# Transformer block: two gated FFNs around a convolution and gated-attention mixer

A Trainium2 kernel in Tile, and a series of changes to it. Each change is traced through the code, then its result is given.

The kernel holds the activations transposed as eight [128, 512] blocks `x[k]` and runs a feed-forward part, a mixer and a second feed-forward part, each inside its own `phase` of buffer pools. `Weights` walks the list `STEPS`: it loads weight units through the sync queue, casts each to a float32r high part on ScalarE, and forms the remainder on VectorE. TensorE then adds three products of high and low parts into PSUM, in six "mm" banks and two "aux" banks. Most large products use a seven-product scheme named by `SEQ`, whose weight sums come from accumulating DMAs on the GpSimd queue and one VectorE add. The framework derives the waits from the accesses to each tile, and a tile of a tag gets its slot at its first write.

## The inputs

The reference program's inputs, by name, type and shape:

~~~text
x: float32 [1, 512, 1024]
norm_ffn1_g: float32 [1, 1024]
ffn1_w_gu: float32 [1, 1024, 5632]
ffn1_w_down: float32 [1, 2816, 1024]
norm_mix_g: float32 [1, 1024]
w_in: float32 [1, 1024, 8208]
conv_w: float32 [1, 3, 1024]
gate_w_up: float32 [1, 16, 512]
gate_b: float32 [1, 512]
gla_norm_g: float32 [1, 1024]
w_out_conv: float32 [1, 1024, 1024]
w_out_gla: float32 [1, 1024, 1024]
w_o: float32 [1, 1024, 1024]
norm_ffn2_g: float32 [1, 1024]
ffn2_w_gu: float32 [1, 1024, 5632]
ffn2_w_down: float32 [1, 2816, 1024]
final_norm_g: float32 [1024]
~~~

## The kernel

This version passes the check below. Parts that the changes do not touch are left out, as marked.

~~~python
from contextlib import ExitStack
import concourse.bass as bass
import concourse.tile as tile
from concourse import mybir
from concourse.masks import make_identity
from concourse._compat import with_exitstack
F32 = mybir.dt.float32
F32R = mybir.dt.float32r
I32 = mybir.dt.int32
AF = mybir.ActivationFunctionType
ALU = mybir.AluOpType
ENG = mybir.EngineType
P = 128
S = 512
D = 1024
KD = D // P
DFF = 2816
KF = DFF // P
HEADS = 4
DK = 128
DV = 256
RANK = 16
CH = 64
NCH = S // CH
NTB = S // P
EPS = 1e-6
TAU = 16.0
CB, CC, CU, QO, KO, VO = 0, 1024, 2048, 3072, 3584, 4096
GL, RO, GA, GB = 5120, 5136, 6160, 7184
V_G1, V_GM, V_G2, V_GLA, V_CONV, V_GB = 0, 8, 16, 24, 32, 56
NVEC = 60
WARM = 10
ODD_FILL = 272
TAIL = 4
def k_parts(kt):
    return [(k0, min(8, kt - k0)) for k0 in range(0, kt, 8)]
def single(mat, kt, col):
    return [(mat, k0, nk, (col,), P) for k0, nk in k_parts(kt)]
def group(mat, kt, cols, slow=False):
    parts = [(0, 1), (1, 1)] if slow else [(0, 2)]
    parts += [(k0, 2) for k0 in range(2, kt, 2)]
    return [(mat, k0, nk, tuple(cols), P) for k0, nk in parts]
def full(mat, kt):
    return [(mat, k, 1, (0,), 1024) for k in range(kt)]
def unit_cols(u):
    return u[2] * len(u[3]) * u[4]
HW = 256
def order(firsts):
    seq = []
    n = len(firsts)
    for i, s in enumerate(firsts):
        if i == 0:
            seq += [(s, "m1"), (s, "p2")]
        seq += [(s, "q6"), (s, "p5"), (s, "q7")]
        if i + 1 < n:
            t = firsts[i + 1]
            seq += [(t, "m1"), (s, "p4")]
            seq += [(t, "p2"), (s, "p3")] if i + 2 < n else [(s, "p3")]
        else:
            seq += [(s, "p2"), (s, "p4"), (s, "p3")]
    return seq
PLAIN1, PLAIN2 = 4, 4
PLAN = []
STEPS = []
ENDS = []
def units(us):
    for u in us:
        STEPS.append((len(PLAN), None))
        PLAN.append(u)
def sets(mat, pairs):
    firsts = []
    for cols in pairs:
        firsts.append(len(PLAN))
        PLAN.extend((mat, 4 * j, 4, (c,), HW) for c in cols for j in range(2))
    STEPS.extend(order(firsts))
MSETS = [("ga", 0), ("gb", 0), ("ga", 1), ("conv", 0), ("gb", 1), ("conv", 1), ("conv", 2),
         ("conv", 3), ("cb", 0), ("cb", 1), ("r", 0), ("r", 1)]
WIDE = 2
SEQ = ("m1", "p5", "q6", "p2", "q7", "p3", "p4")
def wide_sets(mat, n=1, col=0):
    for w in range(n):
        subs = []
        for u in range(2):
            subs.append(len(PLAN))
            PLAN.extend((mat, 8 * w + 4 * j + 2 * u, 2, (col + 512 * c,), 512)
                        for c in range(2) for j in range(2))
        for p in SEQ:
            STEPS.extend((n, p) for n in subs)
def ffn_plan(up, down, plain, slow):
    units(group(up, KD, (0, DFF, P, DFF + P), slow))
    for f in range(2, plain):
        units(single(up, KD, f * P))
        units(single(up, KD, DFF + f * P))
    sets(up, [(s * HW, DFF + s * HW) for s in range(plain // 2, KF // 2)])
    wide_sets(down, WIDE)
    units(full(down, KF)[8 * WIDE :])
    ENDS.append(len(STEPS))
def mixer_plan():
    units(group("w_in", KD, (QO, KO, QO + P, KO + P)))
# ... lines 100 to 103 left out
    base = {"ga": GA, "gb": GB, "cb": CB, "r": RO}
    sets("w_in", [(CC + i * HW, CU + i * HW) if n == "conv" else
                  (base[n] + 2 * i * HW, base[n] + (2 * i + 1) * HW) for n, i in MSETS])
    for d in range(KD):
# ... lines 108 to 116 left out
def offset(n):
    return sum(P * unit_cols(u) for u in PLAN[:n])
@with_exitstack
def block_kernel(ctx: ExitStack, tc: tile.TileContext, xT, vecs, gf, gup, wgl, wts, out):
    nc = tc.nc
    front = ctx.enter_context(tc.tile_pool(name="front", bufs=1))
    keep = ctx.enter_context(tc.tile_pool(name="keep", bufs=1))
    ps = ctx.enter_context(tc.tile_pool(name="ps", bufs=6, space=bass.MemoryType.PSUM))
    pa = ctx.enter_context(tc.tile_pool(name="pa", bufs=2, space=bass.MemoryType.PSUM))
    cnt = [0]
    pools = {}
    def phase(odd, **bufs):
        stack = ExitStack()
        for n, b in bufs.items():
            pools[n] = stack.enter_context(
                tc.tile_pool(name=n if n != "small" else odd, bufs=b, reuse_waits="tile"))
        return stack
    def tile_of(pool, shape, dtype=F32):
        cnt[0] += 1
        return pools[pool].tile(shape, dtype, tag=pool, name=f"{pool}{cnt[0]}")
    def T(dtype=F32):
        return tile_of("tp", [P, S], dtype)
    def MM():
        cnt[0] += 1
        return ps.tile([P, S], F32, tag="mm", name=f"mm{cnt[0]}")
    def AUX():
        cnt[0] += 1
        return pa.tile([P, S], F32, tag="aux", name=f"aux{cnt[0]}")
    ones = front.tile([P, P], F32, tag="ones", name="ones")
    fill = front.tile([P, 24], F32, tag="fill", name="fill")
    nc.gpsimd.memset(fill, 0.0)
    nc.gpsimd.memset(ones, 1.0)
    warm = AUX()
    for i in range(WARM):
        nc.tensor.matmul(warm[:, :P], ones, ones, start=True, stop=True)
    warm_act = front.tile([P, 1], F32, tag="warm_act", name="warm_act")
    nc.scalar.activation(warm_act, ones[:, 0:1], AF.Silu)
    vec = front.tile([P, NVEC], F32, tag="vec", name="vec")
    nc.scalar.dma_start(vec, vecs)
    dram = ctx.enter_context(tc.tile_pool(name="dram", bufs=1, space=bass.MemoryType.DRAM))
    def big(name):
        return keep.tile([P, KD, S], F32, tag="X", name=name)
    XS = [big("X")]
    x = [XS[0][:, k] for k in range(KD)]
    for n, b in (("wh", 3), ("wl", 3), ("op", 14)):
        pools[n] = ctx.enter_context(tc.tile_pool(name=n, bufs=b))
    acc_row = ctx.enter_context(tc.tile_pool(name="acc_row", bufs=1))
    class Weights:
        def __init__(self, ahead):
            self.ahead = ahead
            self.issued = 0
            self.taken = 0
            self.end = 0
            self.ready = []
            self.raw = {}
            self.loads = {}
            self.sums = {}
        def phase(self, early, first=6):
            self.early = early
            lo, self.end = self.end, [e for e in ENDS if e > self.end][0]
            for i in range(lo, self.end):
                n, p = STEPS[i]
                if p == "m1":
                    after = STEPS[i - 1][1] is not None and PLAN[STEPS[i - 1][0]][4] > HW
                    wait = PLAN[n][4] == HW and after
                    self.loads.setdefault(max(lo, i - (8 if wait else first)), []).append(n)
                    first = 6
                    self.sums.setdefault(max(lo + 3, i - 3), []).append(n)
            self.fetch(lo)
        def fetch(self, at):
            inside = at < self.end and STEPS[at][1] is not None
            for n, p in STEPS[at : min(at + (3 if inside else self.early), self.end)]:
                if p is None and n not in self.raw:
                    self.raw[n] = self.dma(n)
                elif p is not None and not inside:
                    break
        def dma(self, n):
            u = PLAN[n]
            w = unit_cols(u)
            o = offset(n)
            t = tile_of("f", [P, 1024])
            nc.sync.dma_start(t[:, :w], wts[o : o + P * w].rearrange("(p n) -> p n", p=P))
            return t
        def add(self, out_, a):
            nc.gpsimd.dma_start(out_, a, accum_op=ALU.add)
        def issue(self):
            at = self.issued
            self.fetch(at)
            for n in self.loads.get(at, ()):
                self.raw[n] = [self.dma(n + i) for i in range(4)] + [tile_of("f", [P, 1024])]
            for n in self.sums.get(at, ()):
                a11, a12, a21, a22, s3 = self.raw[n]
                nc.vector.tensor_tensor(out=s3, in0=a11, in1=a21, op=ALU.add)
                self.add(a21, a22)
            n, p = STEPS[at]
            w = unit_cols(PLAN[n])
            if p is None:
                raw = self.raw[n]
            else:
                a11, a12, a21, a22, s3 = self.raw[n]
                raw = {"m1": a11, "p2": a12, "q6": a11, "p5": a21, "q7": s3, "p4": a22,
                       "p3": a12}[p]
            late = at >= len(STEPS) - TAIL or ENDS[0] - TAIL <= at < ENDS[0] - 2
            h = tile_of("op" if late else "wh", [P, 1024], F32R)
            l = tile_of("op" if late else "wl", [P, 1024], F32R)
            self.cast = nc.scalar.copy(h[:, :w], raw[:, :w]).ins
            nc.vector.tensor_tensor(out=l[:, :w], in0=raw[:, :w], in1=h[:, :w].bitcast(F32),
                                    op=ALU.subtract)
            if p == "m1":
                self.add(a11, a21)
            if p == "p2":
                self.add(a12, a11)
            self.issued += 1
            self.ready.append((h, l))
        def take(self, unit=None):
            n, p = STEPS[self.taken]
            assert unit is None or PLAN[n] == unit, (PLAN[n], unit)
            while self.issued < self.end and self.issued <= self.taken + self.ahead:
                self.issue()
            self.taken += 1
            return self.ready.pop(0)
    W = Weights(2)
    ident = front.tile([P, P], F32, tag="ident", name="ident")
    make_identity(nc, ident)
    ones_r = front.tile([P, P], F32R, tag="ones_r", name="ones_r")
    nc.gpsimd.tensor_copy(ones_r, ones)
    def mm3(o, wh, wl, ah, al, first, last):
        nc.tensor.matmul(o, wh, ah, start=first, stop=False)
        nc.tensor.matmul(o, wh, al, start=False, stop=False)
        nc.tensor.matmul(o, wl, ah, start=False, stop=last)
    def mm_single(mat, kt, col, ah, al):
        o = MM()
        for u in single(mat, kt, col):
            h, l = W.take(u)
            for i in range(u[2]):
                k = u[1] + i
                mm3(o, h[:, i * P : (i + 1) * P], l[:, i * P : (i + 1) * P],
                    ah[k], al[k], k == 0, k == kt - 1)
        return o
    def mm_group(mat, kt, cols, ah, al, extra=None, slow=False):
        o = [MM() for _ in cols]
        n = len(cols)
        for u in group(mat, kt, cols, slow):
            h, l = W.take(u)
            for i in range(u[2]):
                k = u[1] + i
                for j, (w, a) in enumerate(((h, ah), (h, al), (l, ah))):
                    for c in range(n):
                        s = (i * n + c) * P
                        nc.tensor.matmul(o[c], w[:, s : s + P], a[k], start=k == 0 and j == 0,
                                         stop=k == kt - 1 and j == 2)
                if extra is not None:
                    extra(k)
        return o
    def split(v):
        h = T(F32R)
        l = T(F32R)
        nc.scalar.copy(h, v)
        nc.vector.tensor_tensor(out=l, in0=v, in1=h.bitcast(F32), op=ALU.subtract)
        return h, l
    def halves(dtype):
        t = tile_of("op", [P, 1024], dtype)
        return t[:, :S], t[:, S:]
    class Norm:
        def __init__(self, goff):
            self.goff = goff
            self.h, self.l = [], []
        def add(self, k, sooner=False):
            xh, xl = self.h, self.l
            if k == 0:
                self.acc = acc_row.tile([P, S], F32, tag="acc", name=f"acc{self.goff}")
            if k % 2 == 0:
                xh.extend(halves(F32R))
                xl.extend(halves(F32R))
            g = vec[:, self.goff + k : self.goff + k + 1]
            if sooner and k == 0:
                nc.vector.tensor_scalar(out=xh[k], in0=x[k], scalar1=g, scalar2=None,
                                        op0=ALU.mult)
            else:
                nc.scalar.activation(xh[k], x[k], AF.Copy, scale=g)
            nc.vector.scalar_tensor_tensor(
                out=xl[k], in0=x[k], scalar=g, in1=xh[k].bitcast(F32),
                op0=ALU.mult, op1=ALU.subtract,
            )
            if k == 0:
                nc.scalar.activation(self.acc, x[k], AF.Square)
            else:
                sq = T()
                nc.scalar.activation(sq, x[k], AF.Square)
                nc.vector.tensor_tensor(out=self.acc, in0=self.acc, in1=sq, op=ALU.add)
        def finish(self):
            return rstd_rows([self.acc], D)[0]
    def rstd_rows(accs, width):
# ... lines 310 to 312 left out
        def small(tag):
            t = front.tile([P, HEADS * 16], F32, tag=tag, name=f"{tag}{i}")
            return t[:, : 16 * n]
# ... lines 316 to 329 left out
        for a in range(n):
# ... lines 331 to 334 left out
            row = acc_row.tile([P, S], F32, tag="row", name=f"row{i}") if n == 1 else T()
            nc.vector.transpose(row, t)
            rows.append(row)
        return rows
    def newton_rsqrt(r, v, s, q):
# ... lines 340 to 345 left out
        nc.vector.tensor_tensor(out=r, in0=s, in1=q, op=ALU.mult)
    def mul(out_, a, b, eng=None):
        (eng or nc.vector).tensor_tensor(out=out_, in0=a, in1=b, op=ALU.mult)
    class Set:
        def __init__(self, group_, done):
            self.group = group_
            self.done = done
            self.bank = {}
            self.v = {}
        def run(self, p):
            b = {"m1": "b", "p2": "a", "q6": "b", "p5": "c", "q7": "b", "p4": "b", "p3": "c"}[p]
            fresh = b not in self.bank
            if fresh:
                self.bank[b] = MM()
            o = self.bank[b]
            bh, bl = self.group.get(p)
            h, l = W.take()
            for k in range(4):
                for e in range(2):
                    s = slice(k * HW + e * P, k * HW + (e + 1) * P)
                    t = slice(k * HW, (k + 1) * HW)
                    to = o[:, e * HW : (e + 1) * HW]
                    for j, (ww, aa) in enumerate(((h, bh), (h, bl), (l, bh))):
                        nc.tensor.matmul(to, ww[:, s], aa[:, t],
                                         start=fresh and k == 0 and e == 0 and j == 0,
                                         stop=k == 3 and j == 2, skip_group_check=True)
            if p == "m1" and self.forked:
                self.bank["a"] = MM()
                nc.scalar.copy(self.bank["a"], o)
            elif p in ("m1", "q6", "q7"):
                v = T()
                nc.scalar.copy(v, o)
                self.v[p] = v
            self.done(self, p)
        def first(self):
            if self.forked:
                return self.bank["a"]
            t = T()
            nc.vector.tensor_tensor(out=t, in0=self.bank["a"], in1=self.v["m1"], op=ALU.add)
            return t
    class Operands:
        ORDER = ("m1", "p2", "p5", "q6", "q7", "p4", "p3")
        def __init__(self, b):
            self.b = b
            self.parts = {}
            self.sums = set()
        def sum(self, p):
            b = self.b
            v = b(*{"m1": (0, 0), "p2": (1, 0), "p5": (0, 0), "q6": (0, 0), "q7": (0, 1),
                    "p4": (1, 0), "p3": (1, 1)}[p])
            if p not in self.sums:
# ... lines 397 to 407 left out
            return v
        def make(self, p):
            if p in self.parts:
                return
            i = self.ORDER.index(p)
            if i > 0:
                self.make(self.ORDER[i - 1])
            v = self.sum(p)
            h, l = (tile_of("op", [P, 1024], F32R) for _ in range(2))
            hv, lv = (t.rearrange("p (k t) -> p k t", t=HW) for t in (h, l))
            nc.scalar.copy(hv, v)
            nc.vector.tensor_tensor(out=lv, in0=v, in1=hv.bitcast(F32), op=ALU.subtract)
            self.parts[p] = (h, l)
        def get(self, p):
            return self.parts[p]
    class DownOperands:
        def __init__(self, b):
            self.b = b
            self.parts = {}
        def early(self):
            v = self.b(0, 1)
            nc.vector.tensor_tensor(out=v, in0=self.b(0, 0), in1=v, op=ALU.subtract)
        def minus(self, a, b):
            nc.vector.scalar_tensor_tensor(out=b, in0=a, scalar=-1.0, in1=b, op0=ALU.mult,
                                           op1=ALU.subtract)
        def make(self, p):
            if p in self.parts:
                return
            b = self.b
            if p == "q6":
                self.minus(b(1, 1), b(0, 1))
            if p == "q7":
                self.minus(b(0, 1), b(0, 0))
            if p == "p4":
                self.minus(b(0, 1), b(1, 0))
            v = b(*{"m1": (0, 0), "p5": (0, 1), "q6": (0, 1), "p2": (1, 0), "q7": (0, 0),
                    "p3": (1, 1), "p4": (1, 0)}[p])
            h, l = (tile_of("op", [P, 1024], F32R) for _ in range(2))
            hv, lv = (t.rearrange("p (k t) -> p k t", t=HW) for t in (h, l))
            nc.scalar.copy(hv, v)
            nc.vector.tensor_tensor(out=lv, in0=v, in1=hv.bitcast(F32), op=ALU.subtract)
            self.parts[p] = (h, l)
        def get(self, p):
            return self.parts[p]
    def natural_set(ops, banks, done, ahead=1):
        used = {"a"}
        for at, p in enumerate(SEQ):
            for q in SEQ[at : at + ahead + 1]:
                ops.make(q)
            n = {"m1": "b", "p2": "a", "q6": "b", "p5": "c", "q7": "b", "p4": "b", "p3": "c"}[p]
            fresh = n not in used
            used.add(n)
            o = banks[n]
            bh, bl = ops.get(p)
            for u in range(2):
                h, l = W.take()
                for i in range(2):
                    k = 2 * u + i
                    wh, wl = (a[:, i * 512 : (i + 1) * 512] for a in (h, l))
                    for t in range(2):
                        s = slice(k * HW + t * P, k * HW + (t + 1) * P)
                        nc.tensor.matmul(o[t], bh[:, s], wh, start=fresh and k == 0,
                                         stop=False, skip_group_check=True)
                        nc.tensor.matmul(o[t], bh[:, s], wl, start=False, stop=False,
                                         skip_group_check=True)
                        nc.tensor.matmul(o[t], bl[:, s], wh, start=False, stop=k == 3,
                                         skip_group_check=True)
            done(p, o)
    def run_sets(make, ahead=2, hooks={}):
        at = W.taken
        seq = []
        while STEPS[at + len(seq)][1] is not None and PLAN[STEPS[at + len(seq)][0]][4] == HW:
            seq.append(STEPS[at + len(seq)])
        sets = {n: None for n, _ in seq}
        number = {n: i for i, n in enumerate(sets)}
        for n, i in number.items():
            sets[n] = make(i)
            sets[n].forked = i > 0
        for i, (n, p) in enumerate(seq):
            for n_, p_ in seq[i : i + ahead + 1]:
                sets[n_].group.make(p_)
            sets[n].run(p)
            for f in hooks.get((number[n], p), ()):
                f()
    def ffn(up, down, norm, nxt, plain, at):
        xh, xl = norm.h, norm.l
        rows = []
        def finish(k):
            if k == at:
                rows.append(norm.finish())
        o = mm_group(up, KD, (0, DFF, P, DFF + P), xh, xl, extra=finish, slow=nxt is not None)
        row = rows[0]
        xn, xn_tile = {}, []
        def normed(j, l):
# ... lines 502 to 547 left out
        def down_operands(w):
            return DownOperands(
                lambda j, l: wides[w][:, 4 * j : 4 * j + 4, l * HW : (l + 1) * HW])
        def up_set(i):
            h = new_hid()
            def done(s, p):
                bank, v = s.bank, s.v
                if p == "p2":
                    s.g1 = T()
                    nc.scalar.activation(s.g1, s.first(), AF.Silu)
                if p == "q7":
                    u2 = T()
                    nc.vector.scalar_tensor_tensor(out=u2, in0=bank["c"], scalar=-1.0, in1=v["q7"],
                                                   op0=ALU.mult, op1=ALU.subtract)
                    s.u2 = u2
                if p == "p4":
                    nc.vector.scalar_tensor_tensor(
                        out=h[:, :, :HW], in0=pair(bank["b"]), scalar=-1.0, in1=pair(s.g1),
                        op0=ALU.mult, op1=ALU.mult)
                if p == "p3":
                    g2 = T()
                    nc.vector.tensor_tensor(out=g2, in0=bank["c"], in1=v["q6"], op=ALU.add)
                    nc.scalar.activation(g2, g2, AF.Silu)
                    mul(h[:, :, HW:], pair(s.u2), pair(g2))
                    if nxt is None and i < KD:
                        natural(i)
                    for w in range(WIDE):
                        if i == 4 * w + 4 - plain // 2:
                            downs.append(down_operands(w))
                            downs[w].early()
            return Set(xo, done)
        def pair(t):
            return t.rearrange("p (e t) -> p e t", t=HW)
        run_sets(up_set)
        def split_hid(k):
            h, l = (tile_of("op", [P, 2, S], F32R) for _ in range(2))
            t = hid[k // 2]
            nc.scalar.copy(h, t)
            nc.vector.tensor_tensor(out=l, in0=t, in1=h.bitcast(F32), op=ALU.subtract)
            return h, l
        down_product(full(down, KF), split_hid, downs, nxt)
    def natural(i):
        X = XS[-1]
        o = AUX()
        for t in range(NTB):
            nc.tensor.transpose(o[:, t * P : (t + 1) * P], X[:, i, t * P : (t + 1) * P], ident)
        nc.scalar.copy(X[:, i], o)
    def down_product(us, split_hid, downs, nxt):
        X = XS[-1]
        def block(c, l):
            return X[:, 4 * c : 4 * c + 4, l * HW : (l + 1) * HW].rearrange(
                "p d (t i) -> p t d i", i=P)
        def grid(t):
            return t.rearrange("p (d i) -> p d i", i=P)
        S_ = {}
        def add(c, l, t, bank, scale):
            at = 2 * l + t, c
            if nxt is not None and at not in S_:
                S_[at] = T()
                nc.scalar.activation(S_[at], bank, AF.Copy, scale=2 * scale)
                return
            if nxt is not None:
                nc.vector.scalar_tensor_tensor(out=S_[at], in0=bank, scalar=2 * scale,
                                               in1=S_[at], op0=ALU.mult, op1=ALU.add)
                return
            x_ = block(c, l)[:, t]
            nc.vector.scalar_tensor_tensor(out=x_, in0=grid(bank), scalar=scale, in1=x_,
                                           op0=ALU.mult, op1=ALU.add)
        A = [MM(), MM()]
        def run_wide(w):
            banks = {"a": A, "b": [(MM, AUX)[w % 2]() for _ in range(2)], "c": [MM(), MM()]}
            def done(p, o):
                for t in range(2):
                    if p == "m1" and w == 0:
                        nc.scalar.copy(A[t], o[t])
                    elif p == "m1":
                        add(0, 0, t, o[t], 0.5)
                    elif p == "q6":
                        add(0, 1, t, o[t], 0.5)
                    elif p in ("p5", "q7"):
                        add(1, 1, t, o[t], -0.5)
                    elif p == "p4":
                        add(1, 0, t, o[t], -0.5)
                    elif p == "p3" and w < WIDE - 1:
                        add(0, 1, t, o[t], 0.5)
            natural_set(downs[w], banks, done)
            return banks["c"]
        for w in range(WIDE):
            C = run_wide(w)
        gr = []
        for e in range(0 if nxt else 2):
            g = acc_row.tile([P, S], F32, tag=("acc", "row")[e], name=f"gr{e}")
            nc.sync.dma_start(g, gf[:, 512 * e : 512 * (e + 1)].to_broadcast([P, 512]))
            gr.append(g)
        o = [[A[0], MM()], [A[1], MM()], [C[0], AUX()], [C[1], AUX()]]
        def mm(t, e, k, w, hl):
            wh, wl = (a[:, 512 * e : 512 * (e + 1)] for a in w)
            a, b = (v[:, k % 2, t * P : (t + 1) * P] for v in hl)
            nc.tensor.matmul(o[t][e], a, wh, start=k == K0 and e == 1, stop=False,
                             skip_group_check=True)
            nc.tensor.matmul(o[t][e], a, wl, start=False, stop=False, skip_group_check=True)
            nc.tensor.matmul(o[t][e], b, wh, start=False, stop=k == KF - 1,
                             skip_group_check=True)
        K0 = 8 * WIDE
        for k in range(K0, KF - TAIL):
            if k % 2 == 0:
                hl = split_hid(k)
            w = W.take(us[k])
            for t in range(NTB):
                for e in range(2):
                    mm(t, e, k, w, hl)
        w = [W.take(u) for u in us[KF - TAIL :]]
        hl = [split_hid(k) for k in range(KF - TAIL, KF, 2)]
        if nxt is not None:
            def back(i):
                o_ = MM()
                for t in range(NTB):
                    nc.tensor.transpose(o_[:, t * P : (t + 1) * P],
                                        S_[t, i // 4][:, i % 4 * P : (i % 4 + 1) * P], ident)
                nc.vector.scalar_tensor_tensor(out=x[i], in0=o_, scalar=0.5, in1=x[i],
                                               op0=ALU.mult, op1=ALU.add)
                nxt.add(i)
            for e in range(2):
                for t in range(NTB):
                    for i in range(TAIL):
                        mm(t, e, KF - TAIL + i, w[i], hl[i // 2])
                    if e == 1 and t % 2 == 0:
                        turned = halves(F32)
                    to = turned[t % 2] if e else S_[t, e]
                    nc.vector.tensor_tensor(out=to, in0=o[t][e], in1=S_[t, e], op=ALU.add)
                    S_[t, e] = to
                    if e == 1:
                        back(t)
            nxt.late = [lambda i=i: back(i) for i in range(NTB, KD)]
            return
        fin = []
        ys = [[] for _ in range(NTB)]
        def blocks(t):
            return t.rearrange("p (d i) -> p d i", i=P)
        last = NTB - 1
        def part(t, e, acc):
            for i in range(TAIL):
                mm(t, e, KF - TAIL + i, w[i], hl[i // 2])
# ... lines 691 to 706 left out
        def begun(t):
            s, b0, v, r, q = fin[t]
            nc.vector.tensor_scalar(out=b0, in0=s[0], scalar1=1.0 / D, scalar2=EPS,
                                    op0=ALU.mult, op1=ALU.add)
# ... lines 711 to 717 left out
        with tc.manual_schedule(engines={ENG.PE, ENG.DVE, ENG.Activation}):
            early = front.tile([P, 1], F32, tag="early", name="early")
            nc.scalar.activation(early, hl[-1][1][:, 1, 0:1].bitcast(F32), AF.Square)
            nc.scalar.activation(early, early, AF.Sqrt)
            for t in range(NTB):
                sm = front.tile([P, 8], F32, tag="fin", name=f"fin{t}", bufs=2)
# ... lines 724 to 733 left out
    def mixer(norm, nxt):
        xh, xl = norm.h, norm.l
        cpool = pools["small"]
        xs = dram.tile([KD, P, S], F32, tag="xs", name="xs")
        gates_d = {n: dram.tile([KD, P, S], F32, tag=n, name=n) for n in ("ga", "gb")}
        for k in range(NTB):
            nc.gpsimd.dma_start(xs[k], x[k])
        Y = [tile_of("y", [P, 2, S + 2]) for _ in range(4)]
        def flat(i):
            return Y[i].rearrange("p e t -> p (e t)")[:, :1024]
        def two(i):
            return flat(i).rearrange("p (e t) -> p e t", e=2)
        QK = [two(0), two(1)] + [tile_of("qk", [P, 2, S]) for _ in range(2)]
# ... lines 747 to 749 left out
        def G_tile(i, dtype=F32):
            cnt[0] += 1
            return pools["g"].tile([P, S], dtype, tag=f"g{i}", name=f"g{i}_{cnt[0]}")
        sc = pools["g"].tile([P, S], F32, tag="sc", name="sc")
        reset = pools["g"].tile([P, S], F32, tag="reset", name="reset")
        gup_w = pools["g"].tile([P, S], F32R, tag="gup_w", name="gup_w")
        glr = pools["g"].tile([P, S], F32R, tag="glr", name="glr")
        stt2 = cpool.tile([P, DV], F32, tag="stt2", name="stt2")
        mask = cpool.tile([P, P], I32, tag="mask", name="mask")
# ... lines 759 to 788 left out
        def gate_k(k):
            if k < NTB:
                norm.late[k]()
                nc.gpsimd.dma_start(xs[NTB + k], x[NTB + k])
            if k == 5:
                rows.append(norm.finish())
            w = gl_w[k // 4][:, k % 4].rearrange("p a b -> p (a b)")
            nc.tensor.matmul(gps[:R3], w, xh[k], start=k == 0, stop=False)
            nc.tensor.matmul(gps[:R3], w, xl[k], start=False, stop=k == KD - 1)
        qk = mm_group("w_in", KD, (QO, KO, QO + P, KO + P), xh, xl, extra=gate_k)
        row = rows[0]
        def evac_q(h, o):
            nc.vector.scalar_tensor_tensor(out=QK[h][:, 0], in0=o, scalar=DK ** -0.5, in1=row,
                                           op0=ALU.mult, op1=ALU.mult)
        def evac_k(h, o):
            mul(QK[h][:, 1], o, row)
        glr_f = T()
        mul(glr_f[:R3], gps[:R3], row[:R3])
        nc.scalar.copy(glr[:R3], glr_f[:R3])
        nc.vector.tensor_tensor(out=glr[2 * R2 : R3], in0=glr_f[2 * R2 : R3],
                                in1=glr[2 * R2 : R3].bitcast(F32), op=ALU.subtract)
        for h in range(2):
            evac_q(h, qk[2 * h])
            evac_k(h, qk[2 * h + 1])
        X = XS[-1]
        done_k = set()
        def normed(j, l):
            for k in range(4 * j, 4 * j + 4):
                if k not in done_k:
                    done_k.add(k)
                    nc.vector.scalar_tensor_tensor(
                        out=x[k], in0=x[k], scalar=vec[:, norm.goff + k : norm.goff + k + 1],
                        in1=row, op0=ALU.mult, op1=ALU.mult)
            return X[:, 4 * j : 4 * j + 4, l * HW : (l + 1) * HW]
        xo = Operands(normed)
        def chunks(t):
            return t.rearrange("p (c t) -> p c t", t=CH)
        def pairs(t):
            return t.rearrange("p (b e t) -> p b e t", e=2, t=CH)
        E, M, KS, EX, QS = (G_tile(i) for i in range(5))
        KX4 = EX.rearrange("p (a b t) -> p a b t", a=2, t=CH)
        QX, KX = KX4[:, 0], KX4[:, 1]
        sm = cpool.tile([P, 2, NCH], F32, tag="sm", name="sm")
        sm4 = sm.rearrange("p a (b e) -> p a b e", e=2)
        d2s = cpool.tile([P, NTB], F32, tag="d2", name="d2")
        ST = [M[:, :DV], M[:, DV:], stt2]
        vs = cpool.tile([P, 16 * HEADS], F32, tag="vs", name="vs")
# ... lines 836 to 861 left out
        def bc(t):
            return t.unsqueeze(2).to_broadcast([P, NTB, CH])
# ... lines 864 to 908 left out
        O = []
# ... lines 910 to 968 left out
        A = [MM(), MM()]
        natural_set(xo, {"a": A, "b": [MM(), MM()], "c": [MM(), MM()]}, v_done)
        OB = big("O").rearrange("p (h e) t -> p h e t", e=2)
        O.extend(OB[:, h] for h in range(HEADS))
        def pads():
            for i in range(4):
                nc.gpsimd.memset(Y[i][:, :, :2], 0.0)
# ... lines 976 to 987 left out
        def pair(t):
            return t.rearrange("p (e t) -> p e t", t=HW)
        def half(l):
            return slice(l * HW, (l + 1) * HW)
# ... lines 992 to 995 left out
                def cw(n):
                    return vec[:, V_CONV + n * KD + j : V_CONV + n * KD + j + 1]
# ... lines 998 to 1004 left out
        def finish_late():
            while late:
                late.pop(0)()
        def conv_done(i):
            def done(s, p):
                bank, v = s.bank, s.v
                u = Y[i][:, :, 2:]
                if p == "p2":
                    s.t1 = s.first()
                    if s.forked:
                        s.t1 = T()
                        nc.scalar.copy(s.t1, bank["a"])
                if p == "q7":
                    s.u2 = T()
                    nc.vector.scalar_tensor_tensor(out=s.u2, in0=bank["c"], scalar=-1.0,
                                                   in1=v["q7"], op0=ALU.mult, op1=ALU.subtract)
                if p == "p4":
                    nc.vector.scalar_tensor_tensor(
                        out=u[:, :, half(0)], in0=pair(bank["b"]), scalar=-1.0, in1=pair(s.t1),
                        op0=ALU.mult, op1=ALU.mult)
                if p == "p3":
                    t2 = T()
                    nc.vector.tensor_tensor(out=t2, in0=bank["c"], in1=v["q6"], op=ALU.add)
                    mul(u[:, :, half(1)], pair(s.u2), pair(t2))
                    late.append(lambda: convolve(i))
            return done
        def cb_done(i):
            def done(s, p):
                bank, v = s.bank, s.v
                y = [Y[2 * i + a][:, :, 2:] for a in range(2)]
                if p == "p4":
                    c = y[1][:, :, half(0)]
                    nc.vector.scalar_tensor_tensor(out=c, in0=pair(bank["b"]), scalar=-1.0, in1=c,
                                                   op0=ALU.mult, op1=ALU.mult)
                    return
                t = quarter(s, p)
                if t is not None:
                    c = y[p == "q7"][:, :, half(p != "p2")]
                    mul(c, pair(t), c)
# ... lines 1044 to 1057 left out
        def act_done(func, use):
            def done(s, p):
                if p == "p4":
                    t = T()
                    nc.scalar.activation(t, s.bank["b"], func or AF.Copy, scale=-1.0)
                else:
                    t = quarter(s, p)
                    if t is None:
                        return
                    if p == "p2" and s.forked:
                        r = T()
                        nc.scalar.activation(r, t, func or AF.Copy)
                        t = r
                    elif func is not None:
                        nc.scalar.activation(t, t, func)
                use(int(p in ("p4", "q7")), int(p in ("q7", "p3")), t)
            return done
        def gate_done(name, i):
            def use(a, l, t):
                d = 4 * i + 2 * a
                nc.scalar.dma_start(
                    gates_d[name][d : d + 2, :, half(l)].rearrange("e p t -> p e t"), pair(t))
            return act_done(None, use)
        def r_done(i):
            def use(a, l, t):
                def f():
                    o = O[2 * i + a][:, :, half(l)]
                    mul(o, o, pair(t))
                late.append(f)
            return act_done(AF.Silu, use)
        kinds = {"ga": lambda i: gate_done("ga", i), "gb": lambda i: gate_done("gb", i),
                 "conv": conv_done, "cb": cb_done, "r": r_done}
        def make(n):
            name, i = MSETS[n]
            f = kinds[name](i)
            def done(s, p):
                if p in ("p2", "p5", "q7", "p4", "p3"):
                    finish_late()
                f(s, p)
            return Set(xo, done)
        run_sets(make, hooks=hooks)
        finish_late()
        def split_pair(v):
            h, l = (tile_of("op", [P, 2, S], F32R) for _ in range(2))
            nc.scalar.copy(h, v)
            nc.vector.tensor_tensor(out=l, in0=v, in1=h.bitcast(F32), op=ALU.subtract)
            return [(h[:, i], l[:, i]) for i in range(2)]
        def parts(v):
            r = [hl for i in v for hl in split_pair(i)]
            return [a for a, _ in r], [b for _, b in r]
# ... lines 1108 to 1115 left out
        def sigmoid(t):
            with tc.issue_after(W.cast):
                nc.scalar.activation(t, t, AF.Sigmoid)
        c_h, c_l = parts([Y[i][:, :, 2:] for i in range(4)])
        m = [two(d // 2)[:, d % 2] for d in range(KD)]
        n64 = [front.tile([P, HEADS * 16], F32, tag=t, name=f"{t}o") for t in
# ... lines 1122 to 1126 left out
        AT = {3: "m1", 4: "p2", 6: "p5"}
        gb = {}
        ga = [gate("ga", d) for d in range(2)]
        x_old = [QK[2 + i][:, j] for i in range(2) for j in range(2)] + [
            pools["g"].tile([P, S], F32, tag=t, name=f"{t}_x") for t in ("sc", "reset", "gup_w", "glr")]
        gb_new = []
        def early_gate(i, a, l, t):
            gb[i, a, l] = gate("gb", 4 * i + 2 * a, l, t)
            gb_new.append(gb[i, a, l])
# ... lines 1136 to 1162 left out
        def gla_done(i):
            def done(s, p):
                if not (i == 1 and p in ("q6", "p5", "q7")):
                    finish_late()
                if p not in ("p2", "q7", "p4", "p3"):
                    return
                a, l = int(p in ("p4", "q7")), int(p in ("q7", "p3"))
                d = 4 * i + 2 * a
                g = gb[i, a, l]
                if p == "p4":
                    nc.vector.scalar_tensor_tensor(out=g, in0=s.bank["b"], scalar=-1.0, in1=g,
                                                   op0=ALU.mult, op1=ALU.mult)
                else:
                    mul(g, quarter(s, p), g)
                y = two(d // 2)
                nc.vector.tensor_tensor(out=y[:, :, half(l)], in0=y[:, :, half(l)], in1=pair(g),
                                        op=ALU.add)
                if p in ("p4", "p3"):
                    def f():
                        for j, (b, c) in enumerate(split_pair(y)):
                            m_h[d + j], m_l[d + j] = b, c
                    late.append(f)
            return done
        def reload():
            XS.append(big("X2"))
            x[:] = [XS[-1][:, k] for k in range(KD)]
        run_sets(lambda i: Set(oo, gla_done(i)), hooks={(0, "p3"): [reload]})
        finish_late()
        def evac(d, o):
            nc.vector.tensor_tensor(out=x[d], in0=o, in1=x_old[d], op=ALU.add)
            nxt.add(d)
        for d, o in enumerate(mm_group("w_o", KD, (0, P, 2 * P, 3 * P), m_h, m_l)):
            evac(d, o)
        for d in range(4, KD - 2):
            evac(d, mm_single("w_o", KD, d * P, m_h, m_l))
        for d, o in [(d, mm_single("w_o", KD, d * P, m_h, m_l)) for d in range(KD - 2, KD)]:
            evac(d, o)
    FFN = dict(f=10, hidw=2, hid=3, tp=9)
    with phase("small1", **FFN):
        W.phase(1)
        n1 = Norm(V_G1)
        for k in range(KD):
            nc.sync.dma_start(x[k], xT[k])
            if k < 2 or k == 3:
                W.issue()
        W.early = 5
        for k in range(KD):
            n1.add(k, sooner=True)
        nm = Norm(V_GM)
        ffn("ffn1_w_gu", "ffn1_w_down", n1, nm, PLAIN1, 5)
    with phase("small2", f=10, tp=6, v=4, qk=2, g=1, y=4, small=1):
        W.phase(4, 5)
        n2 = Norm(V_G2)
        mixer(nm, n2)
    with phase("small3", **FFN):
        W.phase(5)
        ffn("ffn2_w_gu", "ffn2_w_down", n2, None, PLAIN2, 5)
def kernel(**inputs):
# ... lines 1221 to 1225 left out
    def cols(a):
        a = _np.asarray(a).reshape(-1, P)
        return a.T
    def block(u):
        mat, k0, nk, cs, w = u
        a = mats[mat]
        b = _np.stack([a[k0 * P : (k0 + nk) * P, c : c + w].reshape(nk, P, w) for c in cs], axis=1)
        return b.transpose(2, 0, 1, 3).reshape(-1)
# ... lines 1234 to 1248 left out
    args = [nc.dram_tensor(n, a.shape, _mybir.dt.from_np(a.dtype), kind="ExternalInput").ap()
            for n, a in arrays.items()]
    args.append(nc.dram_tensor("y", (NTB, 2, P, 512), _mybir.dt.float32, kind="ExternalOutput").ap())
# ... lines 1252 to 1257 left out
~~~

## The check

Each version is built for the chip and then run in the instruction-level simulator with its race detector on. The run must end, and the outputs must be finite and agree with the reference within bounds. A version can fail by a data race (a PSUM bank conflict among them), a semaphore race, a deadlock, NaN or inf, wrong values, a read of memory that it has not written, or a refusal by the build. The simulator fills memory that was never written with NaN and refuses most reads of bytes that still belong to an earlier tile. Tile gives a tile its slot at its first write; tiles of one tag take their slots in the order in which the code first writes them, while other ready work may be reordered; a deadlock over slots is found when the kernel is built.

## Change 1, to the kernel above

This one passes the check and is taken as given; a later change starts from it.

~~~diff
--- before.py
+++ after.py
@@ -615,8 +615,31 @@
                                            op0=ALU.mult, op1=ALU.add)
         A = [MM(), MM()]
         def run_wide(w):
+            ops = downs[w]
             banks = {"a": A, "b": [(MM, AUX)[w % 2]() for _ in range(2)], "c": [MM(), MM()]}
-            def done(p, o):
+            used = {"a"}
+            for at, p in enumerate(SEQ):
+                for q in SEQ[at : at + 2]:
+                    ops.make(q)
+                n = {"m1": "b", "p2": "a", "q6": "b", "p5": "c", "q7": "b", "p4": "b",
+                     "p3": "c"}[p]
+                fresh = n not in used
+                used.add(n)
+                o = banks[n]
+                bh, bl = ops.get(p)
+                for u in range(2):
+                    h, l = W.take()
+                    for i in range(2):
+                        k = 2 * u + i
+                        wh, wl = (a[:, i * 512 : (i + 1) * 512] for a in (h, l))
+                        for t in range(2):
+                            s = slice(k * HW + t * P, k * HW + (t + 1) * P)
+                            nc.tensor.matmul(o[t], bh[:, s], wh, start=fresh and k == 0,
+                                             stop=False, skip_group_check=True)
+                            nc.tensor.matmul(o[t], bh[:, s], wl, start=False, stop=False,
+                                             skip_group_check=True)
+                            nc.tensor.matmul(o[t], bl[:, s], wh, start=False, stop=k == 3,
+                                             skip_group_check=True)
                 for t in range(2):
                     if p == "m1" and w == 0:
                         nc.scalar.copy(A[t], o[t])
@@ -630,7 +653,6 @@
                         add(1, 0, t, o[t], -0.5)
                     elif p == "p3" and w < WIDE - 1:
                         add(0, 1, t, o[t], 0.5)
-            natural_set(downs[w], banks, done)
             return banks["c"]
         for w in range(WIDE):
             C = run_wide(w)
@@ -797,6 +819,7 @@
             nc.tensor.matmul(gps[:R3], w, xl[k], start=False, stop=k == KD - 1)
         qk = mm_group("w_in", KD, (QO, KO, QO + P, KO + P), xh, xl, extra=gate_k)
         row = rows[0]
+        row2 = acc_row.tile([P, S], F32, tag="acc", name="row2")
         def evac_q(h, o):
             nc.vector.scalar_tensor_tensor(out=QK[h][:, 0], in0=o, scalar=DK ** -0.5, in1=row,
                                            op0=ALU.mult, op1=ALU.mult)
~~~

## Change 2, on top of change 1

~~~diff
--- before.py
+++ after.py
@@ -824,12 +824,13 @@
             nc.vector.scalar_tensor_tensor(out=QK[h][:, 0], in0=o, scalar=DK ** -0.5, in1=row,
                                            op0=ALU.mult, op1=ALU.mult)
         def evac_k(h, o):
-            mul(QK[h][:, 1], o, row)
+            mul(QK[h][:, 1], o, row2)
         glr_f = T()
         mul(glr_f[:R3], gps[:R3], row[:R3])
         nc.scalar.copy(glr[:R3], glr_f[:R3])
         nc.vector.tensor_tensor(out=glr[2 * R2 : R3], in0=glr_f[2 * R2 : R3],
                                 in1=glr[2 * R2 : R3].bitcast(F32), op=ALU.subtract)
+        mul(row2, row, row)
         for h in range(2):
             evac_q(h, qk[2 * h])
             evac_k(h, qk[2 * h + 1])
~~~

The change writes the square of `row` into `row2` and makes `evac_k` multiply the key projections by `row2` instead of `row`. Two things are to be checked: whether `QK[h][:, 1]` receives the normalisation factor that the reference applies to the keys, and whether `row2` takes the single "acc" slot only after the last read of the earlier accumulator and frees it before the next one.

`Norm.add` stores the high and low parts of `x[k]` times the gain `g`, without the row factor. The factor comes after the product: `evac_q` uses `in1=row` and `glr_f` is `mul(glr_f[:R3], gps[:R3], row[:R3])`, each once. The projection is linear, so one factor `row` normalises a token. `mul(row2, row, row)` now makes `row2` the square, and `mul(QK[h][:, 1], o, row2)` applies it to the keys for `h` = 0 and 1. Each such key carries `row` twice, while its query carries it once. The surplus differs from token to token, because the columns of `row` are the `S` = 512 tokens, and it vanishes only where `row` is 1.

The slot is in order. The earlier "acc" tile is read for the last time through `norm.finish()` in `gate_k(5)`, whose result `row` is the input of `row2`. `evac_k` reads `row2` long before `nxt.add(0)` writes the next accumulator. The build and the run finish, with wrongly scaled keys.

Verdict: it gives wrong values.

Result: the version gave wrong values.

~~~text
output 0 (1, 512, 1024): relative error 5.539e-02 (under 2e-2 is asked for); farthest at (0, 401, 477): 4.671977519989014 for -4.1274003982543945
~~~

## Change 3, to the kernel above

~~~diff
--- before.py
+++ after.py
@@ -1197,7 +1197,7 @@
             evac(d, mm_single("w_o", KD, d * P, m_h, m_l))
         for d, o in [(d, mm_single("w_o", KD, d * P, m_h, m_l)) for d in range(KD - 2, KD)]:
             evac(d, o)
-    FFN = dict(f=10, hidw=2, hid=3, tp=9)
+    FFN = dict(f=1, hidw=2, hid=3, tp=9)
     with phase("small1", **FFN):
         W.phase(1)
         n1 = Norm(V_G1)
@@ -1210,7 +1210,7 @@
             n1.add(k, sooner=True)
         nm = Norm(V_GM)
         ffn("ffn1_w_gu", "ffn1_w_down", n1, nm, PLAIN1, 5)
-    with phase("small2", f=10, tp=6, v=4, qk=2, g=1, y=4, small=1):
+    with phase("small2", f=1, tp=6, v=4, qk=2, g=1, y=4, small=1):
         W.phase(4, 5)
         n2 = Norm(V_G2)
         mixer(nm, n2)
~~~

The change lowers the buffer count of pool "f" from 10 to 1 in all three phases and leaves the tag of its tiles as it is. Two things are to be checked: whether the slots of tag "f" suffice for the five tiles of `self.raw[n]` that a set holds at once, and whether the tiles that `fetch` loads ahead can get slots in the order of their first writes.

`self.raw[n] = [self.dma(n + i) for i in range(4)] + [tile_of("f", [P, 1024])]` gives a set five tiles of tag "f", which `issue` unpacks as `a11, a12, a21, a22, s3`. `dma` writes its tile at once, so the tag's first writes run `a11`, `a12`, `a21`, `a22`, with `s3` after them. The tag now has one slot. `a11` takes it and returns it after its last reader. Two of its readers, `nc.vector.tensor_tensor(out=s3, in0=a11, in1=a21, op=ALU.add)` and `self.add(a11, a21)`, also read `a21`.

The circle closes in four steps. The DMA into `a12` waits for the slot that `a11` holds. `a21` may not be first written before `a12`. The sum into `s3` waits for `a21`. `a11` is not released before that sum.

The tiles that `fetch` loads before the first set do not block: each is read only by its own step's copy and subtraction, so they pass through the slot one after another. The first set of the first phase then stops the build.

Verdict: it deadlocks.

Result: the version deadlocked.

~~~text
DeadlockException: Deadlock detected!
Tile f36_221 (needed by I-222, InstDMACopy from kernel.py::198) is waiting for a slot of tag 'f' of pool 'f' (bufs=1); all of that tag's slots are held by f35_219.
Tile op92_543 (needed by I-545, InstTensorCopy from kernel.py::418) is waiting for a slot of tag 'op' of pool 'op' (bufs=14); all of that tag's slots are held by op11_147, op12_148, op14_157, op15_158, op18_169, op19_170, op22_181, op23_182, op56_361, op57_362, op61_376, op62_377, op76_458, op77_459.
If the tiles on a line above must be live at the same time, raise bufs= for their tag or give some of them another tag.
  line 1252, in kernel: with _tile.TileContext(nc) as tc:
~~~

## Change 4, to the kernel above

This one passes the check and is taken as given; a later change starts from it.

~~~diff
--- before.py
+++ after.py
@@ -76,6 +76,7 @@
 MSETS = [("ga", 0), ("gb", 0), ("ga", 1), ("conv", 0), ("gb", 1), ("conv", 1), ("conv", 2),
          ("conv", 3), ("cb", 0), ("cb", 1), ("r", 0), ("r", 1)]
 WIDE = 2
+SLOTS = 10
 SEQ = ("m1", "p5", "q6", "p2", "q7", "p3", "p4")
 def wide_sets(mat, n=1, col=0):
     for w in range(n):
@@ -171,8 +172,10 @@
             self.raw = {}
             self.loads = {}
             self.sums = {}
+            self.first = {}
         def phase(self, early, first=6):
             self.early = early
+            self.until = [-1] * SLOTS
             lo, self.end = self.end, [e for e in ENDS if e > self.end][0]
             for i in range(lo, self.end):
                 n, p = STEPS[i]
@@ -187,27 +190,44 @@
             inside = at < self.end and STEPS[at][1] is not None
             for n, p in STEPS[at : min(at + (3 if inside else self.early), self.end)]:
                 if p is None and n not in self.raw:
-                    self.raw[n] = self.dma(n)
+                    self.raw[n] = self.dma(n, STEPS.index((n, None)))
                 elif p is not None and not inside:
                     break
-        def dma(self, n):
+        def slot(self, until):
+            i = min(range(SLOTS), key=lambda j: self.until[j])
+            self.until[i] = until
+            cnt[0] += 1
+            return pools["f"].tile([P, 1024], F32, tag=f"f{i}", name=f"f{cnt[0]}")
+        def dma(self, n, until):
             u = PLAN[n]
             w = unit_cols(u)
             o = offset(n)
-            t = tile_of("f", [P, 1024])
+            t = self.slot(until)
             nc.sync.dma_start(t[:, :w], wts[o : o + P * w].rearrange("(p n) -> p n", p=P))
             return t
-        def add(self, out_, a):
-            nc.gpsimd.dma_start(out_, a, accum_op=ALU.add)
+        def load_set(self, n):
+            a = {p: STEPS.index((n, p)) for p in SEQ}
+            for i in range(self.issued, a["m1"]):
+                if STEPS[i][1] is None and STEPS[i][0] not in self.raw:
+                    self.raw[STEPS[i][0]] = self.dma(STEPS[i][0], i)
+            a21 = self.dma(n + 2, max(a["p5"], a["m1"] + 3))
+            a11 = self.dma(n, a["p2"] + 3)
+            a22 = self.dma(n + 3, a["p4"])
+            s3 = self.slot(a["q7"])
+            a12 = self.dma(n + 1, a["p3"])
+            self.raw[n] = [a11, a12, a21, a22, s3]
+        def add(self, out_, a, after=None):
+            with ExitStack() if after is None else tc.issue_after(after):
+                return nc.gpsimd.dma_start(out_, a, accum_op=ALU.add).ins
         def issue(self):
             at = self.issued
             self.fetch(at)
             for n in self.loads.get(at, ()):
-                self.raw[n] = [self.dma(n + i) for i in range(4)] + [tile_of("f", [P, 1024])]
+                self.load_set(n)
             for n in self.sums.get(at, ()):
                 a11, a12, a21, a22, s3 = self.raw[n]
                 nc.vector.tensor_tensor(out=s3, in0=a11, in1=a21, op=ALU.add)
-                self.add(a21, a22)
+                self.first[n] = self.add(a21, a22)
             n, p = STEPS[at]
             w = unit_cols(PLAN[n])
             if p is None:
@@ -223,7 +243,8 @@
             nc.vector.tensor_tensor(out=l[:, :w], in0=raw[:, :w], in1=h[:, :w].bitcast(F32),
                                     op=ALU.subtract)
             if p == "m1":
-                self.add(a11, a21)
+                twin = n + 4 if STEPS[at + 1] == (n + 4, "m1") else n
+                self.add(a11, a21, self.first[twin])
             if p == "p2":
                 self.add(a12, a11)
             self.issued += 1
@@ -1197,7 +1218,7 @@
             evac(d, mm_single("w_o", KD, d * P, m_h, m_l))
         for d, o in [(d, mm_single("w_o", KD, d * P, m_h, m_l)) for d in range(KD - 2, KD)]:
             evac(d, o)
-    FFN = dict(f=10, hidw=2, hid=3, tp=9)
+    FFN = dict(f=1, hidw=2, hid=3, tp=9)
     with phase("small1", **FFN):
         W.phase(1)
         n1 = Norm(V_G1)
@@ -1210,7 +1231,7 @@
             n1.add(k, sooner=True)
         nm = Norm(V_GM)
         ffn("ffn1_w_gu", "ffn1_w_down", n1, nm, PLAIN1, 5)
-    with phase("small2", f=10, tp=6, v=4, qk=2, g=1, y=4, small=1):
+    with phase("small2", f=1, tp=6, v=4, qk=2, g=1, y=4, small=1):
         W.phase(4, 5)
         n2 = Norm(V_G2)
         mixer(nm, n2)
~~~

## Change 5, on top of change 4

~~~diff
--- before.py
+++ after.py
@@ -261,18 +261,15 @@
     make_identity(nc, ident)
     ones_r = front.tile([P, P], F32R, tag="ones_r", name="ones_r")
     nc.gpsimd.tensor_copy(ones_r, ones)
-    def mm3(o, wh, wl, ah, al, first, last):
-        nc.tensor.matmul(o, wh, ah, start=first, stop=False)
-        nc.tensor.matmul(o, wh, al, start=False, stop=False)
-        nc.tensor.matmul(o, wl, ah, start=False, stop=last)
     def mm_single(mat, kt, col, ah, al):
         o = MM()
         for u in single(mat, kt, col):
             h, l = W.take(u)
-            for i in range(u[2]):
-                k = u[1] + i
-                mm3(o, h[:, i * P : (i + 1) * P], l[:, i * P : (i + 1) * P],
-                    ah[k], al[k], k == 0, k == kt - 1)
+            for j, (w, a) in enumerate(((h, ah), (h, al), (l, ah))):
+                for i in range(u[2]):
+                    k = u[1] + i
+                    nc.tensor.matmul(o, w[:, i * P : (i + 1) * P], a[k], start=j == k == 0,
+                                     stop=j == 2 and k == kt - 1)
         return o
     def mm_group(mat, kt, cols, ah, al, extra=None, slow=False):
         o = [MM() for _ in cols]
@@ -381,12 +378,12 @@
             o = self.bank[b]
             bh, bl = self.group.get(p)
             h, l = W.take()
-            for k in range(4):
-                for e in range(2):
-                    s = slice(k * HW + e * P, k * HW + (e + 1) * P)
-                    t = slice(k * HW, (k + 1) * HW)
-                    to = o[:, e * HW : (e + 1) * HW]
-                    for j, (ww, aa) in enumerate(((h, bh), (h, bl), (l, bh))):
+            for j, (ww, aa) in enumerate(((h, bh), (h, bl), (l, bh))):
+                for k in range(4):
+                    for e in range(2):
+                        s = slice(k * HW + e * P, k * HW + (e + 1) * P)
+                        t = slice(k * HW, (k + 1) * HW)
+                        to = o[:, e * HW : (e + 1) * HW]
                         nc.tensor.matmul(to, ww[:, s], aa[:, t],
                                          start=fresh and k == 0 and e == 0 and j == 0,
                                          stop=k == 3 and j == 2, skip_group_check=True)
@@ -482,17 +479,14 @@
             bh, bl = ops.get(p)
             for u in range(2):
                 h, l = W.take()
-                for i in range(2):
-                    k = 2 * u + i
-                    wh, wl = (a[:, i * 512 : (i + 1) * 512] for a in (h, l))
-                    for t in range(2):
-                        s = slice(k * HW + t * P, k * HW + (t + 1) * P)
-                        nc.tensor.matmul(o[t], bh[:, s], wh, start=fresh and k == 0,
-                                         stop=False, skip_group_check=True)
-                        nc.tensor.matmul(o[t], bh[:, s], wl, start=False, stop=False,
-                                         skip_group_check=True)
-                        nc.tensor.matmul(o[t], bl[:, s], wh, start=False, stop=k == 3,
-                                         skip_group_check=True)
+                for j, (ww, aa) in enumerate(((h, bh), (h, bl), (l, bh))):
+                    for i in range(2):
+                        k = 2 * u + i
+                        for t in range(2):
+                            s = slice(k * HW + t * P, k * HW + (t + 1) * P)
+                            nc.tensor.matmul(o[t], aa[:, s], ww[:, i * 512 : (i + 1) * 512],
+                                             start=fresh and j == k == 0,
+                                             stop=j == 2 and k == 3, skip_group_check=True)
             done(p, o)
     def run_sets(make, ahead=2, hooks={}):
         at = W.taken
@@ -661,22 +655,22 @@
             nc.sync.dma_start(g, gf[:, 512 * e : 512 * (e + 1)].to_broadcast([P, 512]))
             gr.append(g)
         o = [[A[0], MM()], [A[1], MM()], [C[0], AUX()], [C[1], AUX()]]
-        def mm(t, e, k, w, hl):
+        def mm(t, e, k, w, hl, js=range(3)):
             wh, wl = (a[:, 512 * e : 512 * (e + 1)] for a in w)
             a, b = (v[:, k % 2, t * P : (t + 1) * P] for v in hl)
-            nc.tensor.matmul(o[t][e], a, wh, start=k == K0 and e == 1, stop=False,
-                             skip_group_check=True)
-            nc.tensor.matmul(o[t][e], a, wl, start=False, stop=False, skip_group_check=True)
-            nc.tensor.matmul(o[t][e], b, wh, start=False, stop=k == KF - 1,
-                             skip_group_check=True)
+            for j in js:
+                nc.tensor.matmul(o[t][e], b if j == 1 else a, wl if j == 2 else wh,
+                                 start=k == K0 and e == 1 and j == 0,
+                                 stop=k == KF - 1 and j == 2, skip_group_check=True)
         K0 = 8 * WIDE
         for k in range(K0, KF - TAIL):
             if k % 2 == 0:
                 hl = split_hid(k)
             w = W.take(us[k])
-            for t in range(NTB):
-                for e in range(2):
-                    mm(t, e, k, w, hl)
+            for j in range(3):
+                for t in range(NTB):
+                    for e in range(2):
+                        mm(t, e, k, w, hl, (j,))
         w = [W.take(u) for u in us[KF - TAIL :]]
         hl = [split_hid(k) for k in range(KF - TAIL, KF, 2)]
         if nxt is not None:
~~~

The change makes the choice of high and low product the outer loop in `mm_single`, `Set.run`, `natural_set` and the main loop of `down_product`, and removes `mm3`. Two things are to be checked: whether the one start matmul in `Set.run` still precedes all writes to both `e` halves of its bank, and whether every sum receives each of its three products once, including through `js` in `mm`.

In `Set.run` the bank `o` has 512 columns, and `e` picks one of its halves of `HW` = 256. The start needs `k`, `e` and `j` all 0, which is the first iteration of the new nest `j`, `k`, `e`. The second iteration writes the half `e` = 1 without a start. The Trainium skill, page PSUM — Partial Sum Buffer, states that a start clears the written bits of the whole bank, and that a matmul without it overwrites where the bit is clear and adds where it is set. So the second half is begun by overwriting, and the other 22 of 24 matmuls add.

The pairs `((h, bh), (h, bl), (l, bh))` stay, so each half gets 4 times 3 products. `mm_single` runs 8 values of `k` under each of three pairs, with its start at `j == k == 0`; the pairs are those of `mm3`, which no other printed line calls. `natural_set` gives every `o[t]` 12 products per name of `SEQ`, and its start, at `j == k == 0` of a fresh bank, comes first. `mm` forms `a` by `wh`, `b` by `wh` and `a` by `wl`; the loop passes each `j` once, and the tail takes `range(3)`. The start of each `o[t][1]` falls on `j` = 0 of `k` = 16, its first matmul.

Verdict: it passes the check.

Result: the version passed the check.

## Change 6, on top of change 5

~~~diff
--- before.py
+++ after.py
@@ -243,8 +243,7 @@
             nc.vector.tensor_tensor(out=l[:, :w], in0=raw[:, :w], in1=h[:, :w].bitcast(F32),
                                     op=ALU.subtract)
             if p == "m1":
-                twin = n + 4 if STEPS[at + 1] == (n + 4, "m1") else n
-                self.add(a11, a21, self.first[twin])
+                self.add(a11, a21)
             if p == "p2":
                 self.add(a12, a11)
             self.issued += 1
@@ -261,6 +260,10 @@
     make_identity(nc, ident)
     ones_r = front.tile([P, P], F32R, tag="ones_r", name="ones_r")
     nc.gpsimd.tensor_copy(ones_r, ones)
+    def mm3(o, wh, wl, ah, al, first, last):
+        nc.tensor.matmul(o, wh, ah, start=first, stop=False)
+        nc.tensor.matmul(o, wh, al, start=False, stop=False)
+        nc.tensor.matmul(o, wl, ah, start=False, stop=last)
     def mm_single(mat, kt, col, ah, al):
         o = MM()
         for u in single(mat, kt, col):
~~~

The change drops the `issue_after` ordering from the accumulating DMA `self.add(a11, a21)` at `m1`, and puts back the function `mm3`. Two things are to be checked: whether `a11` still gains `a21` only after `a22` was added to `a21` and the `m1` operands were read, and whether the accumulating DMAs of twin sets can complete in any permitted order without a cyclic wait over the `f{i}` slots.

At its sums step, `max(lo + 3, i - 3)` against `m1` at `i`, `issue` writes `s3` from `a11` and `a21` and calls `self.add(a21, a22)`. At `m1` it casts `a11` into `h`, forms `l`, and then calls `self.add(a11, a21)`. That DMA reads the `a21` which the first add writes, and it writes the `a11` which `s3`, `h` and `l` read. The Trainium skill, page DMA: Bandwidth & Descriptors, asks such a DMA to wait for the earlier one's completion semaphore. The tracking of tile accesses yields this wait, and those for the readers of `a11`, without `issue_after`.

With `twin` equal to `n` the dropped edge repeated the dependency through `a21`. With `n + 4` it named an add on the tiles of the twin set, which this DMA neither reads nor writes. An add writes a tile that already has its slot, so it waits for none, and `slot` chooses tags from step numbers that the change leaves alone. The first writes of each tag keep their order, so the wait graph loses edges and gains none. Defining `mm3` issues no instruction.

Verdict: it passes the check.

Result: the version passed the check.
